# A change to a kernel

A Trainium2 kernel in Tile for eight cores. Each change is traced through the code before it is run; then its result is given, and at the end why.

## The inputs

From the reference program:

~~~python
D_MODEL = 1024
BATCH = 1
SEQ = 256
DEPTH = 2
SSM_WIDTH = D_MODEL // 2
SSM_GROUP = 16
SSM_GROUPS = SSM_WIDTH // SSM_GROUP
SSM_STATE = 64
ATTN_WIDTH = D_MODEL - SSM_WIDTH
ATTN_HEAD_DIM = 64
ATTN_HEADS = ATTN_WIDTH // (2 * ATTN_HEAD_DIM)
IN_COLS = SSM_WIDTH + 3 * ATTN_WIDTH
D_FF = 2752
N_EXPERTS = 8
TOP_K = 2
D_FF_EXPERT = 3584
N_DENSE = (DEPTH + 1) // 2
N_MOE = DEPTH // 2
Q_BLOCK = 128
NORM_EPS = 1e-6
STEP_MIN = 1e-3
STEP_MAX = 1e-1
kernel_name = "hymba_style_s5_diffattn_moe_encoder"
~~~

The reference program's inputs, by name, type and shape, before any split over the cores:

~~~text
x: bfloat16 [1, 256, 1024]
g_mix: bfloat16 [2, 1024]
w_in: bfloat16 [2, 1024, 2048]
ssm_lambda_re: bfloat16 [2, 2, 32, 64]
ssm_lambda_im: bfloat16 [2, 2, 32, 64]
ssm_log_step: bfloat16 [2, 2, 32]
ssm_b_re: bfloat16 [2, 2, 32, 64, 16]
ssm_b_im: bfloat16 [2, 2, 32, 64, 16]
ssm_c_re: bfloat16 [2, 2, 32, 16, 64]
ssm_c_im: bfloat16 [2, 2, 32, 16, 64]
ssm_d: bfloat16 [2, 512]
w_glu: bfloat16 [2, 512, 512]
b_glu: bfloat16 [2, 512]
g_ssm_out: bfloat16 [2, 512]
lambda_q1: bfloat16 [2, 64]
lambda_k1: bfloat16 [2, 64]
lambda_q2: bfloat16 [2, 64]
lambda_k2: bfloat16 [2, 64]
g_subln: bfloat16 [2, 128]
w_out: bfloat16 [2, 1024, 1024]
g_ffn: bfloat16 [2, 1024]
dense_w_gate: bfloat16 [1, 1024, 2752]
dense_w_up: bfloat16 [1, 1024, 2752]
dense_w_down: bfloat16 [1, 2752, 1024]
w_router: bfloat16 [1, 1024, 8]
b_router: bfloat16 [1, 8]
moe_w_gate: bfloat16 [1, 8, 1024, 3584]
moe_w_up: bfloat16 [1, 8, 1024, 3584]
moe_w_down: bfloat16 [1, 8, 3584, 1024]
g_final: bfloat16 [1024]
~~~

## The kernel

This version passes the check below. Parts that the changes do not touch are left out, as marked.

~~~python
import contextlib
import math
import concourse.bass as bass
from concourse import mybir
BF = mybir.dt.bfloat16
F32 = mybir.dt.float32
F16 = mybir.dt.float16
I32 = mybir.dt.int32
ALU = mybir.AluOpType
ACTF = mybir.ActivationFunctionType
AX = mybir.AxisListType
MESH = ("core_a", "core_b", "hbm")
RG = [list(range(8))]
EPS = 1e-6
NA, NB, NC_, ND = 2, 6, 2, 5
NP = NA + NB + NC_ + ND
DBG = False
DBGN = []
def input_shard_spec():
    return {
        "ssm_lambda_re": (None, None, MESH, None),
        "ssm_lambda_im": (None, None, MESH, None),
        "ssm_log_step": (None, None, MESH),
        "ssm_b_re": (None, None, MESH, None, None),
        "ssm_b_im": (None, None, MESH, None, None),
        "ssm_c_re": (None, None, MESH, None, None),
        "ssm_c_im": (None, None, MESH, None, None),
        "ssm_d": (None, MESH),
# ... lines 29 to 37 stand in the diff
    out = outs[0]
    V, S, G, T = nc.vector, nc.scalar, nc.gpsimd, nc.tensor
    pid = nc.partition_id()
    DBGN.clear()
    def dump(name, ap, shape, dt):
        if DBG:
            d = nc.dram_tensor("dbg_" + name, shape, dt)
            nc.sync.dma_start(out=d[tuple(slice(None) for _ in shape)], in_=ap)
            DBGN.append("dbg_" + name)
    st = contextlib.ExitStack()
    with st:
        cst = st.enter_context(tc.sbuf_pool(name="cst", bufs=1, side="left"))
        act = st.enter_context(tc.sbuf_pool(name="act", bufs=1, side="left"))
        act2 = act
        rga = st.enter_context(tc.sbuf_pool(name="rga", bufs=1, side="right"))
        wk = st.enter_context(tc.sbuf_pool(name="wk", bufs=2, side="left"))
        pps = st.enter_context(tc.psum_pool(name="pps", bufs=4))
        lst = st.enter_context(contextlib.ExitStack())
        ssm = lst.enter_context(tc.sbuf_pool(name="ssm", bufs=1, side="left"))
        wp = lst.enter_context(tc.sbuf_pool(name="wp", bufs=1, side="left"))
        fst = lst.enter_context(contextlib.ExitStack())
        fp = fst.enter_context(tc.sbuf_pool(name="fp", bufs=1, side="left"))
        tst = st.enter_context(contextlib.ExitStack())
        tmp_p = tst.enter_context(tc.sbuf_pool(name="tmp", bufs=1, side="right"))
        def ps():
            return pps.tile([128, 512], F32, name="ps", bufs=3)
        def pm():
            return pps.tile([128, 512], F32, name="pm", bufs=1)
        def pa():
            return pps.tile([128, 512], F32, name="pa")
        SYNC = mybir.DependencyInfo(mybir.DependencyClass.Sync, mybir.DependencyReason.DATA)
        def after(inst, prev):
            if prev is not None:
                tc.add_manual_dep(inst.ins, prev.ins.name, SYNC)
        ld = nc.sync.dma_start
        lstep = tmp_p.tile([128, 16], BF, name="lstep")
        ld(out=lstep[:], in_=ins["ssm_log_step"].rearrange("i d g -> (i d g)").unsqueeze(0).to_broadcast([128, 16]))
        lam16 = tmp_p.tile([16, 2, 2, 64], BF, name="lam16")
        for j, nm in enumerate(("ssm_lambda_re", "ssm_lambda_im")):
            ld(out=lam16[:, j], in_=ins[nm].rearrange("i d g p -> (i d g) p").unsqueeze(1).to_broadcast([16, 2, 64]))
        cn = tmp_p.tile([128, 2, 2, 64], BF, name="cn")
        for j, nm in enumerate(("ssm_c_re", "ssm_c_im")):
            ld(out=cn[:, :, j, :], in_=ins[nm].rearrange("i d g h p -> (d g h) i p"))
        braw = tmp_p.tile([16, 2, 1024], BF, name="braw")
        ld(out=braw[:, 0], in_=ins["ssm_b_re"].rearrange("i d g p h -> (i d g) (p h)"))
        ld(out=braw[:, 1], in_=ins["ssm_b_im"].rearrange("i d g p h -> (i d g) (p h)"))
        x_sb = act.tile([128, 2, 1024], BF, name="x_sb", tag="sA")
        ld(out=x_sb[:], in_=ins["x"][0].rearrange("(a p) d -> p a d", p=128))
        rowt = tmp_p.tile([50, 128], BF, name="rowt")
        ld(out=rowt[0:16], in_=ins["g_mix"].rearrange("i (k p) -> (i k) p", p=128))
        ld(out=rowt[16:32], in_=ins["g_ffn"].rearrange("i (k p) -> (i k) p", p=128))
        ld(out=rowt[32:40], in_=ins["g_final"].rearrange("(k p) -> k p", p=128))
        ld(out=rowt[40:48], in_=ins["g_ssm_out"].rearrange("i (k p) -> (i k) p", p=128))
        ld(out=rowt[48:50], in_=ins["g_subln"][:, :])
        w_u, w_qkv = [], []
        def load_win(i):
            wu = wp.tile([128, 8, 64], BF, name=f"wu{i}", tag="wu")
            wq = wp.tile([128, 8, 3, 128], BF, name=f"wq{i}", tag="wq")
            w_u.append(wu)
            w_qkv.append(wq)
            wr = ins["w_in"][i].rearrange("(k p) c -> p k c", p=128)
            first = ld(out=wu[:], in_=wr[:, :, bass.ds(pid * 64, 64)])
            for s in range(3):
                ld(out=wq[:, :, s, :], in_=wr[:, :, bass.ds((pid // 2) * 128 + 512 * (s + 1), 128)])
# ... lines 102 to 104 left out
        ld(out=d16[:], in_=ins["ssm_d"].rearrange("i (g h) -> h i g", h=16))
        lqk = tmp_p.tile([1, 4, 2, 64], BF, name="lqk")
        for j, nm in enumerate(("lambda_q1", "lambda_k1", "lambda_q2", "lambda_k2")):
            ld(out=lqk[:, j], in_=ins[nm].rearrange("(o i) d -> o i d", o=1))
        xo = tmp_p.tile([32, 1024], BF, name="xo")
        ld(out=xo[:], in_=ins["x"][0][bass.ds(pid * 32, 32), :])
        bglu = cst.tile([1, 2, 512], BF, name="bglu")
        ld(out=bglu[:], in_=ins["b_glu"].rearrange("(o i) c -> o i c", o=1))
        w_glu, w_out = [], []
        def load_wo(i, gate=None):
            w_glu.append(wp.tile([128, 4, 512], BF, name="wglu", tag="wglu"))
            w_out.append(wp.tile([128, 8, 1024], BF, name="wo", tag="wo"))
            after(ld(out=w_glu[i][:], in_=ins["w_glu"][i].rearrange("(r p) c -> p r c", p=128)), gate)
            after(ld(out=w_out[i][:, 4:8], in_=ins["w_out"][i][512:1024, :].rearrange("(r p) c -> p r c", p=128)), gate)
            after(ld(out=w_out[i][:, 0:4], in_=ins["w_out"][i][0:512, :].rearrange("(r p) c -> p r c", p=128)), gate)
        load_wo(0)
        FT = [(0, 128), (128, 128), (256, 88)]
        wfg = fp.tile([128, 8, 344], BF, name="wfg")
        wfu = fp.tile([128, 8, 344], BF, name="wfu")
        wfd = fp.tile([128, 3, 1024], BF, name="wfd")
        ld(out=wfg[:], in_=ins["dense_w_gate"][0].rearrange("(k p) c -> p k c", p=128))
        ld(out=wfu[:], in_=ins["dense_w_up"][0].rearrange("(k p) c -> p k c", p=128))
        ld(out=wfd[:, 0:2, :], in_=ins["dense_w_down"][0][0:256, :].rearrange("(k p) c -> p k c", p=128))
        ld(out=wfd[0:88, 2, :], in_=ins["dense_w_down"][0][256:344, :])
        brt = cst.tile([1, 8], BF, name="brt")
        ld(out=brt[:], in_=ins["b_router"][:, :])
# ... lines 131 to 147 stand in the diff
                wtiles.append(wload(pool, len(wtiles), f"{tag}{j}", gate))
        prefetch(rga, 0, NA, "ra")
        class InOrder:
            def __init__(self, eng):
                self.eng = eng
            def __getattr__(self, nm):
                fn = getattr(self.eng, nm)
                def call(*a, **k):
                    return tc.keep_in_program_order(fn(*a, **k))
                return call
        V, S, T, G = InOrder(nc.vector), InOrder(nc.scalar), InOrder(nc.tensor), InOrder(nc.gpsimd)
        iof = cst.tile([128, 256], F32, name="iof")
        G.iota(iof[:], [[1, 256]], base=0, channel_multiplier=0, allow_small_or_imprecise_dtypes=True)
        iop = cst.tile([128, 1], F32, name="iop")
        G.iota(iop[:], [[0, 1]], base=0, channel_multiplier=1, allow_small_or_imprecise_dtypes=True)
        NK = 50
        kv = tmp_p.tile([128, 2, NK], F32, name="kv")
# ... lines 165 to 173 left out
        ones = cst.tile([128, 128], BF, name="ones")
        V.memset(ones[:], 1.0)
        pih = cst.tile([128, 1], F32, name="pih")
        V.memset(pih[:], 1.570796)
        nhalf = cst.tile([128, 2], F32, name="nhalf")
        V.memset(nhalf[:], -0.5)
        ident = cst.tile([128, 128], BF, name="ident")
        V.tensor_scalar(out=ident[:], in0=iof[:, 0:128], scalar1=iop[:], scalar2=None, op0=ALU.is_equal)
        sg = cst.tile([128, 1], F32, name="sg")
        V.tensor_scalar(out=sg[:], in0=iop[:], scalar1=63.5, scalar2=-2.0, op0=ALU.is_gt, op1=ALU.mult)
        V.tensor_scalar(out=sg[:], in0=sg[:], scalar1=1.0, scalar2=None, op0=ALU.add)
        swp = cst.tile([128, 256], BF, name="swp")
        V.tensor_copy(swp[:, 0:128], ident[:])
        V.tensor_copy(swp[:, 128:192], ident[:, 64:128])
        V.tensor_scalar(out=swp[:, 192:256], in0=ident[:, 0:64], scalar1=-1.0, scalar2=None, op0=ALU.mult)
        ssw = swp[:, 128:256]
        kv8 = tmp_p.tile([128, 8, NK], F32, name="kv8")
        for d in range(2):
            V.tensor_copy(kv8[:, d * 4 : d * 4 + 4], kv[:, d].unsqueeze(1).to_broadcast([128, 4, NK]))
        def pow1(dst, src, n, scale):
            m = wk.tile([128, 2], F32, name="pw_m")
            nc.gpsimd.tensor_scalar(out=m[:, 0:n], in0=src, scalar1=scale, scalar2=EPS, op0=ALU.mult, op1=ALU.add)
            nc.gpsimd.tensor_tensor(out=dst, in0=m[:, 0:n], in1=nhalf[:, 0:n], op=ALU.pow)
        def spin(n, dep=None, eng=None):
            p = pm()
            eng = eng or nc.tensor
            for j in range(n):
                after(eng.matmul(p[:], ident[:], swp[:, 0:256].unsqueeze(1).to_broadcast([128, 2, 256]), start=True, stop=True), dep if j == 0 else None)
        step = tmp_p.tile([128, 16], F32, name="step")
        S.activation(step[:], lstep[:], ACTF.Exp)
        p = ps()
        for j in range(2):
            T.matmul(p[:, j * 16 : j * 16 + 16], lam16[:, j].rearrange("q d p -> q (d p)"), ident[0:16, 0:16], start=True, stop=True)
        lm = tmp_p.tile([128, 2, 16], F32, name="lm")
        V.tensor_copy(lm[:], p[:, 0:32].rearrange("p (j q) -> p j q", j=2))
        at = tmp_p.tile([128, 2, 16], F32, name="at")
        V.tensor_tensor(out=at[:, 0], in0=lm[:, 0], in1=step[:], op=ALU.mult)
        V.scalar_tensor_tensor(out=at[:, 1], in0=lm[:, 1], scalar=1.0 / (2 * math.pi), in1=step[:], op0=ALU.mult, op1=ALU.mult)
        p_b = ps()
        bv = braw[:].rearrange("q c (p h) -> q h (c p)", h=16)
        for hh in range(16):
            T.matmul(p_b[:, hh * 16 : hh * 16 + 16], bv[:, hh], ident[0:16, 0:16], start=True, stop=True)
        p_c = ps()
        for i in range(2):
            T.matmul(p_c[:, i * 128 : i * 128 + 128], cn[:, i].rearrange("q a p -> q (a p)"), ident[:], start=True, stop=True)
# ... lines 219 to 225 left out
        def ssm_tables(i, V, S, G, between=None, gate=None):
# ... lines 227 to 229 left out
            after(V.tensor_tensor(out=kt[:], in0=kv8[:], in1=at[:, 1, q0 : q0 + 8].unsqueeze(2).to_broadcast([128, 8, NK]), op=ALU.mult), gate)
            ka = tmp_p.tile([128, 8, 18], F32, name="ka")
            after(V.tensor_tensor(out=ka[:], in0=kv8[:, :, 0:18], in1=at[:, 0, q0 : q0 + 8].unsqueeze(2).to_broadcast([128, 8, 18]), op=ALU.mult), gate)
            rho = tmp_p.tile([128, 8, 18], F32, name="rho")
            S.activation(rho[:], ka[:], ACTF.Exp)
            rnd = tmp_p.tile([128, 8, NK], F32, name="rnd")
            V.tensor_scalar(out=rnd[:], in0=kt[:], scalar1=MAGIC, scalar2=MAGIC, op0=ALU.add, op1=ALU.subtract)
            V.tensor_tensor(out=kt[:], in0=kt[:], in1=rnd[:], op=ALU.subtract)
            S.activation(sn[:], kt[:], ACTF.Sin, scale=TWO_PI)
            V.scalar_tensor_tensor(out=rnd[:], in0=kt[:], scalar=-1.0, in1=kt[:], op0=ALU.mult, op1=ALU.max)
            S.activation(co[:], rnd[:], ACTF.Sin, scale=-TWO_PI, bias=pih[:])
# ... lines 241 to 244 left out
            G.tensor_copy(RD[:, 0:4], rho[:, 0:4, 8:9].to_broadcast([128, 4, 32]))
            G.tensor_copy(RD[:, 4:8], rho[:, 4:8, 0:1].to_broadcast([128, 4, 32]))
# ... lines 247 to 277 left out
        for i in range(2):
            w1_m.append(ssm.tile([128, 8, 144], F16, name=f"w1_{i}"))
            w2_m.append(ssm.tile([128, 8, 128], F16, name=f"w2_{i}"))
            win_m.append(ssm.tile([128, 8, 256], F16, name=f"win_{i}"))
            mm_m.append(ssm.tile([128, 4, 128], F16, name=f"mm_{i}"))
        bc4 = lambda t, n: t.unsqueeze(2).to_broadcast([128, 8, n, 16])
        ac4 = lambda t, n: t.unsqueeze(3).to_broadcast([128, 8, n, 16])
        def ssm_build(i, V, G, S, gate=None):
# ... lines 286 to 320 left out
        def ssm_build2(i, parts, V, gate=None):
# ... lines 322 to 324 left out
            after(V.tensor_tensor(out=w1v, in0=u1[:], in1=u2[:], op=ALU.add), gate)
            t1 = tmp_p.tile([128, 8, 8, 16], F32, name="t1")
            t1i = V.tensor_tensor(out=t1[:], in0=ac4(LA[:, :, 9:17], 8), in1=bc4(Bb1[:], 8), op=ALU.mult)
            after(t1i, gate)
            wb = tmp_p.tile([128, 8, 128], F16, name="wb")
            mk["wb"] = V.tensor_tensor(out=wb[:].rearrange("p q (j h) -> p q j h", h=16), in0=t1[:], in1=t2[:], op=ALU.subtract)
            return wb
        def ssm_w2(i, T, S, gate=None):
            w1, w2 = w1_m[i], w2_m[i]
            for d in range(2):
                p = ps()
                o = 16 if d == 0 else 0
                after(T.matmul(p[:], ssw, w1[:, d * 4 : d * 4 + 4, o : o + 128], start=True, stop=True), gate if d == 0 else None)
                S.copy(w2[:, d * 4 : d * 4 + 4, :].rearrange("p q c -> p (q c)"), p[:])
        def ssm_win(i, wb, T, S, V, gate=None):
            win = win_m[i]
            for q in range(0, 8, 2):
                p = ps()
                for r in range(2):
                    after(T.matmul(p[:, r * 256 : r * 256 + 256], wb[:, q + r], swp[:], start=True, stop=True), gate)
                dst = win[:, q : q + 2, :].rearrange("p q c -> p (q c)")
                if q % 4:
                    V.tensor_copy(dst, p[:])
                else:
                    S.copy(dst, p[:])
        def ssm_local(i, T, V, gate=None):
            w1, mm = w1_m[i], mm_m[i]
            p = pm()
            for g in range(4):
                for l in range(8):
                    c0 = g * 128 + 112 - 16 * l
                    after(T.matmul(p[:, g * 128 + 16 * l : g * 128 + 128], bpad[i][:, c0 : c0 + 128], w1[:, g, 0 : 128 - 16 * l], start=(l == 0), stop=False), gate if l == 0 else None)
                for l in range(8):
                    c0 = (4 + g) * 128 + 112 - 16 * l
                    T.matmul(p[:, g * 128 : g * 128 + 16 * l + 16], bpad[i][:, c0 : c0 + 128], w1[:, 4 + g, 128 - 16 * l : 144], start=False, stop=(l == 7))
            for g in range(4):
                V.scalar_tensor_tensor(out=mm[:, g], in0=ident[:], scalar=dsk[:, i * 4 + g : i * 4 + g + 1], in1=p[:, g * 128 : g * 128 + 128], op0=ALU.mult, op1=ALU.add)
        rs0 = cst.tile([128, 2], F32, name="rs0")
        pow1(rs0[:], ss[:], 2, 1.0 / 1024)
        S.activation(xn[:, 0], x_sb[:, 0], ACTF.Copy, scale=rs0[:, 0:1])
        S.activation(xn[:, 1], x_sb[:, 1], ACTF.Copy, scale=rs0[:, 1:2])
        p = ps()
        T.matmul(p[:, 0:50], rowt[:], ident[0:50, 0:50], start=True, stop=True)
        gvt = cst.tile([128, 50], F32, name="gvt")
# ... lines 369 to 372 left out
        for k in range(8):
            p = pa()
            for a in range(2):
                T.matmul(p[:, a * 128 : a * 128 + 128], xn[:, a, k * 128 : k * 128 + 128], ident[:], start=True, stop=True)
            S.activation(hT[:, k], p[:, 0:256], ACTF.Copy, scale=gvf[:, 0, k : k + 1])
        p_d = ps()
        T.matmul(p_d[:, 0:8], d16r[:].rearrange("p l h -> p (l h)"), d16[:].rearrange("p i g -> p (i g)"), start=True, stop=True)
        dsk = cst.tile([128, 8], F32, name="dsk")
        V.tensor_copy(dsk[:], p_d[:, 0:8])
        bsel = cst.tile([64, 4, 240], BF, name="bsel")
        nc.gpsimd.memset(bsel[:], 0.0)
        nc.gpsimd.tensor_copy(bsel[:, :, 112:128], ident[0:64, 0:64].rearrange("p (g h) -> p g h", h=16))
        V, S, G = nc.vector, nc.scalar, nc.gpsimd
        with tc.issue_after(mk["wb"].ins):
            tab = tmp_p.tile([128, 3, 8], F32, name="tab")
            V.tensor_copy(tab[:, 2], iof[:, 0:8])
            for c in range(2):
                V.memset(tab[:, 0].rearrange("p (a b) -> p a b", b=2)[:, :, c], float(c))
            for c in range(4):
                V.memset(tab[:, 1, 2 * c : 2 * c + 2], -(2.0 ** (-2.0 * (c + 1))))
            cs = cst.tile([128, 3], F32, name="cs")
            V.tensor_copy(cs[:], tab[:, :, bass.ds(pid, 1)].rearrange("p a o -> p (a o)"))
            b1 = cs[:, 0:1]
            b0t = cst.tile([128, 1], F32, name="b0t")
            V.tensor_scalar(out=b0t[:], in0=b1, scalar1=-1.0, scalar2=1.0, op0=ALU.mult, op1=ALU.add)
            relf = tmp_p.tile([128, 256], F32, name="relf")
            tqp = cst.tile([128, 1], F32, name="tqp")
            V.scalar_tensor_tensor(out=tqp[:], in0=b1, scalar=128.0, in1=iop[:], op0=ALU.mult, op1=ALU.add)
            V.tensor_scalar(out=relf[:], in0=iof[:], scalar1=tqp[:], scalar2=None, op0=ALU.subtract)
            rel = cst.tile([128, 256], BF, name="rel")
            V.scalar_tensor_tensor(out=rel[:], in0=relf[:], scalar=-1.0, in1=relf[:], op0=ALU.mult, op1=ALU.max)
            nsl = cst.tile([128, 128], BF, name="nsl")
            V.tensor_scalar(out=nsl[:], in0=ident[:], scalar1=cs[:, 1:2], scalar2=None, op0=ALU.mult)
            fsel = cst.tile([128, 8, 176], BF, name="fsel")
            G.memset(fsel[:], 0.0)
            idl = ident[:].rearrange("p (l h) -> p l h", h=16)
            V.tensor_scalar(out=fsel[:, :, 48:64], in0=idl, scalar1=b0t[:], scalar2=None, op0=ALU.mult)
            V.tensor_scalar(out=fsel[:, :, 112:128], in0=idl, scalar1=b1, scalar2=None, op0=ALU.mult)
            gsof = cst.tile([128, 2, 4], F32, name="gsof")
            V.tensor_scalar(out=gsof[:].rearrange("p i r -> p (i r)"), in0=gvt[:, 40:48], scalar1=0.5, scalar2=None, op0=ALU.mult)
            gsm = cst.tile([128, 2, 2], F32, name="gsm")
            linit = [0.8 - 0.6 * math.exp(-0.3 * i) for i in range(2)]
            for i in range(2):
                V.tensor_scalar(out=gsm[:, i, 0:1], in0=gvt[:, 48 + i : 49 + i], scalar1=b0t[:], scalar2=1.0 - linit[i], op0=ALU.mult, op1=ALU.mult)
                V.tensor_scalar(out=gsm[:, i, 1:2], in0=gvt[:, 48 + i : 49 + i], scalar1=b1, scalar2=1.0 - linit[i], op0=ALU.mult, op1=ALU.mult)
            one1 = cst.tile([1, 128], F32, name="one1")
            G.memset(one1[:], 1.0)
            epsr = cst.tile([1, 32], F32, name="epsr")
            G.memset(epsr[:], EPS)
            ones_d = cst.tile([128, 128], BF, name="ones_d")
# ... lines 423 to 430 stand in the diff
        T = nc.tensor
        def rsq(dst, src, n):
            y = wk.tile([128, 32], F32, name="nt_y")[:, 0:n]
            t = wk.tile([128, 32], F32, name="nt_t")[:, 0:n]
            V.tensor_scalar(out=y.bitcast(I32), in0=src.bitcast(I32), scalar1=-0.5, scalar2=1597463007.0, op0=ALU.mult, op1=ALU.add)
            for it in range(2):
                V.tensor_tensor(out=t, in0=y, in1=y, op=ALU.mult)
                V.scalar_tensor_tensor(out=t, in0=t, scalar=-0.5, in1=src, op0=ALU.mult, op1=ALU.mult)
                V.scalar_tensor_tensor(out=dst if it else y, in0=t, scalar=1.5, in1=y, op0=ALU.add, op1=ALU.mult)
        nlam = cst.tile([128, 2], F32, name="nlam")
        def load_lam():
            lpr = tmp_p.tile([1, 2, 2, 64], F32, name="lpr")
            for j in range(2):
                after(G.tensor_tensor(out=lpr[:, j], in0=lqk[:, 2 * j], in1=lqk[:, 2 * j + 1], op=ALU.mult), mk["kT"])
            lsm = cst.tile([1, 2, 2], F32, name="lsm")
            V.tensor_reduce(out=lsm[:], in_=lpr[:], axis=AX.X, op=ALU.add)
            lex = cst.tile([1, 4], F32, name="lex")
            S.activation(lex[:], lsm[:].rearrange("o a b -> o (a b)"), ACTF.Exp)
            lam = cst.tile([1, 2], F32, name="lam")
            V.tensor_tensor(out=lam[:], in0=lex[:, 2:4], in1=lex[:, 0:2], op=ALU.subtract)
            for i in range(2):
                V.tensor_scalar(out=lam[:, i : i + 1], in0=lam[:, i : i + 1], scalar1=-linit[i], scalar2=None, op0=ALU.add)
# ... lines 453 to 455 left out
        xT = cst.tile([128, 8, 32], F32, name="xT")
        def load_xT():
            p = pm()
            for k in range(8):
                T.matmul(p[:, k * 32 : k * 32 + 32], xo[:, k * 128 : k * 128 + 128], ident[0:32, 0:32], start=True, stop=True)
            S.copy(xT[:], p[:, 0:256].rearrange("p (k t) -> p k t", k=8))
        def norm_T(gi, name, hi_lo=False):
# ... lines 463 to 465 left out
            G.tensor_tensor(out=xg[:], in0=xT[:], in1=gvf[:, gi].unsqueeze(2).to_broadcast([128, 8, 32]), op=ALU.mult)
            p = ps()
# ... lines 468 to 472 left out
            return xg, rs[:].unsqueeze(1).to_broadcast([128, 8, 32])
        def exchange(dst, src, **kw):
            with tc.collective(replica_groups=RG, shared_outs=[dst], sems=1) as cc:
                (recv,) = cc.sems
                inc = cc.remote_dma_broadcast_einops(dst, src, remote_sem=recv, **kw)
                cc.wait_inc(recv, inc, acquire=[dst])
        def mixer(i, rhs):
            T = T0 if i == 0 else nc.tensor
            win, w1, w2, mm = win_m[i], w1_m[i], w2_m[i], mm_m[i]
            p_u = pa()
# ... lines 483 to 488 left out
            p_q = pa()
            for k in range(8):
                T.matmul(p_q[:, 0:256], w_qkv[i][:, k, 0], rhs(k), start=(k == 0), stop=(k == 7))
            p = pa()
# ... lines 493 to 498 left out
            S.copy(U[:, 1], pv[:, :, ::-1])
            if i == 0:
                ssm_win(0, wb0, T, S, V)
            p_P, p_Q = ps(), ps()
# ... lines 503 to 507 left out
            p_k = pa()
            for k in range(8):
                T.matmul(p_k[:, 0:256], w_qkv[i][:, k, 1], rhs(k), start=(k == 0), stop=(k == 7))
            p_v = pa()
# ... lines 512 to 514 left out
            S.copy(vT[:], p_v[:, 0:256])
            p_v = pa()
            for a in range(2):
                T.matmul(p_v[:, a * 128 : a * 128 + 128], vT[:, a * 128 : a * 128 + 128], ident[:], start=True, stop=True)
            kT = act.tile([128, 256], F16, name="kT")
            mk["kT"] = S.copy(kT[:], p_k[:, 0:256])
            vv = act.tile([128, 2, 128], F16, name="vv")
            S.copy(vv[:].rearrange("p a e -> p (a e)"), p_v[:, 0:256])
# ... lines 523 to 525 left out
            V.scalar_tensor_tensor(out=q2[:], in0=p_q[:, 128:256], scalar=b1, in1=qs[:], op0=ALU.mult, op1=ALU.add)
# ... lines 527 to 553 left out
            p_y = ps()
# ... lines 555 to 602 left out
            of = act.tile([128, 128], F32, name="of")
# ... lines 604 to 607 left out
            on = act.tile([128, 128], F16, name="on")
# ... lines 609 to 686 left out
        for fi, (f0, fn) in enumerate(FT):
            pg = ps()
# ... lines 689 to 692 left out
            pu = ps()
            for k in range(8):
                T.matmul(pu[0:fn, 0:256], wfu[:, k, f0 : f0 + fn], H0v[:, :, k], start=(k == 0), stop=(k == 7))
            tg = wk.tile([128, 256], F32, name="tg")
            S.activation(tg[0:fn], pg[0:fn, 0:256], ACTF.Tanh, scale=0.5)
            V.scalar_tensor_tensor(out=tg[0:fn], in0=tg[0:fn], scalar=1.0, in1=pg[0:fn, 0:256], op0=ALU.add, op1=ALU.mult)
            V.scalar_tensor_tensor(out=ff[0:fn, fi], in0=tg[0:fn], scalar=0.5, in1=pu[0:fn, 0:256], op0=ALU.mult, op1=ALU.mult)
        load_wo(1, mk["ff"])
        parts1 = ssm_build(1, V, G, S, mk["ff"])
        snd0 = act.tile([128, 8, 8, 32], F16, name="snd0", tag="sB")
        for dp in range(4):
            pd = ps()
            for r in range(2):
                dt = dp * 2 + r
                for fi, (f0, fn) in enumerate(FT):
                    T.matmul(pd[:, r * 256 : r * 256 + 256], wfd[0:fn, fi, dt * 128 : dt * 128 + 128], ff[0:fn, fi], start=(fi == 0), stop=(fi == 2))
            src = pd[:].rearrange("p (d s t) -> p s d t", d=2, s=8)
            dst = snd0[:, :, dp * 2 : dp * 2 + 2, :]
            if dp % 2:
                g_sn = V.tensor_copy(dst, src)
            else:
                S.copy(dst, src)
# ... lines 715 to 728 left out
        rgb = st.enter_context(tc.sbuf_pool(name="rgb", bufs=1, side="right", reuse_waits="tile"))
        H1v = H1[:].rearrange("p r (k t) -> p r k t", k=8)
        mixer(1, lambda k: H1v[:, :, k])
        rgc = st.enter_context(tc.sbuf_pool(name="rgc", bufs=1, side="right", reuse_waits="tile"))
# ... lines 733 to 737 left out
        hf = act2.tile([128, 8, 32], F32, name="hf")
        V.tensor_tensor(out=hf[:], in0=xg[:], in1=rsb, op=ALU.mult)
        ms = act2.tile([128, 256], F16, name="ms")
        extk = act2.tile([1, 3], F32, name="extk")
        for j, m in enumerate((127.0, 255.0, 511.0)):
            G.memset(extk[:, j : j + 1], m)
        gs = act2.tile([128, 64], F16, name="gs")
        hhi = ms[:, 0:256].rearrange("p (k t) -> p k t", k=8)
        S.copy(hhi, hf[:])
        hlo = act2.tile([128, 8, 32], F16, name="hlo")
        V.tensor_tensor(out=hlo[:], in0=hf[:], in1=hhi, op=ALU.subtract)
        p = ps()
        T.matmul(p[0:32, 0:8], ones[0:1, 0:32], brt[:], start=True, stop=False)
# ... lines 751 to 754 left out
        lg = act2.tile([32, 8], F32, name="lg")
        V.tensor_copy(lg[:], p[0:32, 0:8])
        mx8 = act2.tile([32, 8], F32, name="mx8")
        V.max(mx8[:], lg[:])
        nm1 = act2.tile([32, 1], F32, name="nm1")
        V.tensor_scalar(out=nm1[:], in0=mx8[:, 0:1], scalar1=-1.0, scalar2=None, op0=ALU.mult)
        el = act2.tile([32, 8], F32, name="el")
        S.activation(el[:], lg[:], ACTF.Exp, bias=nm1[:])
        gt = act2.tile([32, 8], F32, name="gt")
        gsum = act2.tile([32, 1], F32, name="gsum")
        V.scalar_tensor_tensor(out=gt[:], in0=lg[:], scalar=mx8[:, 1:2], in1=el[:], op0=ALU.is_ge, op1=ALU.mult, accum_out=gsum[:])
        V.reciprocal(gsum[:], gsum[:])
        V.tensor_scalar(out=gt[:], in0=gt[:], scalar1=gsum[:], scalar2=None, op0=ALU.mult)
        idf = act2.tile([32, 32], F32, name="idf")
        G.tensor_copy(idf[:], ident[0:32, 0:32])
        p = ps()
# ... lines 771 to 773 left out
        V.tensor_tensor(out=gs[0:8, 32:64], in0=p[0:8, 0:32], in1=gs[0:8, 0:32], op=ALU.subtract)
        lag = act2.tile([8, 32], F16, name="lag")
        V.tensor_copy(lag[:], gs[0:8, 32:64])
        mk["gs"] = V.tensor_copy(lag[:], lag[:])
        prefetch(rgc, 1, NC_ - 1, "rc", mk["gs"])
        lst.close()
        mwk = st.enter_context(tc.sbuf_pool(name="mwk", bufs=1, side="left", reuse_waits="tile"))
        rgs = st.enter_context(contextlib.ExitStack())
        rgd = rgs.enter_context(tc.sbuf_pool(name="rgd", bufs=1, side="right", reuse_waits="tile"))
        H2 = act2.tile([128, 8, 256], F16, name="H2")
        Gx = act2.tile([128, 8, 64], F16, name="Gx")
        with tc.collective(replica_groups=RG, shared_outs=[H2[:], Gx[:]], sems=2) as cc:
            rh, rg = cc.sems
            n_h = cc.remote_dma_broadcast_einops(H2[:], ms[:], remote_sem=rh, repeat="R p f -> S p R f")
            n_g = cc.remote_dma_broadcast_einops(Gx[:], gs[:], remote_sem=rg, repeat="R p f -> S p R f")
            cc.wait_inc(rh, n_h, acquire=[H2[:]])
            cc.wait_inc(rg, n_g, acquire=[Gx[:]])
        H2v = H2[:].rearrange("p r (k t) -> p r k t", k=8)
        gall = act2.tile([8, 2, 8, 32], F16, name="gall")
        mk["h2"] = V.tensor_copy(gall[:], Gx[0:8].rearrange("e r (h t) -> e h r t", h=2))
        prefetch(rgd, 0, ND, "rd", mk["gs"])
# ... lines 795 to 826 stand in the diff
            for kk in range(2):
                p = W4[2 * a + kk]
                for k in range(4):
                    T.matmul(p[:, k * 128 : k * 128 + 128], H2c[:, kk * 4 + k, a * 4 : a * 4 + 4].rearrange("p r t -> p (r t)"), ident[:], start=True, stop=True)
                if kk:
                    V.tensor_copy(htk[:, a, kk * 512 : kk * 512 + 512], p[:])
                else:
                    S.copy(htk[:, a, kk * 512 : kk * 512 + 512], p[:])
        snd1 = act2.tile([128, 8, 8, 32], F16, name="snd1", tag="sC")
        def wtile(n):
            if n < NP:
# ... lines 838 to 945 stand in the diff
        finp = st.enter_context(tc.sbuf_pool(name="finp", bufs=1, side="right", reuse_waits="tile"))
        xg, rsb = norm_T(4, "fin")
        fo = finp.tile([128, 8, 32], F16, name="fo")
        V.tensor_tensor(out=fo[:], in0=xg[:], in1=rsb, op=ALU.mult)
        fr = finp.tile([32, 1024], BF, name="fr")
        for kk in range(2):
            p = ps()
            for k in range(4):
                T.matmul(p[0:32, k * 128 : k * 128 + 128], fo[:, kk * 4 + k], ident[:], start=True, stop=True)
            if kk:
                V.tensor_copy(fr[:, 512:1024], p[0:32, :])
            else:
                S.copy(fr[:, 0:512], p[0:32, :])
        fa = finp.tile([32, 8, 1024], BF, name="fa")
        exchange(fa[:], fr[:], repeat="R p f -> S p R f")
        nc.sync.dma_start(out=out[0].rearrange("(r p) d -> p r d", p=32), in_=fa[:])
~~~

## The check

Each version is built for the chip and then run in the instruction-level simulator with its race detector on. The run must end, and the outputs must be finite and agree with the reference within bounds. A version can fail by a data race, a semaphore race, a deadlock, NaN or inf, wrong values, a read of memory that it has not written, or a refusal by the build. The simulator fills memory that was never written with NaN and refuses most reads of bytes that still belong to an earlier tile. Tile gives a tile its slot at its first write; tiles of one tag take their slots in the order in which the code first writes them, while other ready work may be reordered; a deadlock over slots is found when the kernel is built.

## Change 1, to the kernel above

~~~diff
--- before.py
+++ after.py
@@ -29,9 +29,9 @@
         "dense_w_gate": (None, None, MESH),
         "dense_w_up": (None, None, MESH),
         "dense_w_down": (None, MESH, None),
-        "moe_w_gate": (None, MESH, None, None),
-        "moe_w_up": (None, MESH, None, None),
-        "moe_w_down": (None, MESH, None, None),
+        "moe_w_gate": (None, ("core_a", "core_b"), None, "hbm"),
+        "moe_w_up": (None, ("core_a", "core_b"), None, "hbm"),
+        "moe_w_down": (None, ("core_a", "core_b"), "hbm", None),
     }
 def kernel(tc, ins, outs):
     nc = tc.nc
@@ -131,17 +131,24 @@
         wrt = cst.tile([128, 8, 8], BF, name="wrt")
         ld(out=wrt[:], in_=ins["w_router"][0].rearrange("(k p) e -> p k e", p=128))
         mk = {}
-        wge = ins["moe_w_gate"][0, 0].rearrange("(k p) f -> p k f", p=128)
-        wue = ins["moe_w_up"][0, 0].rearrange("(k p) f -> p k f", p=128)
-        wde = ins["moe_w_down"][0, 0].rearrange("(k p) f -> p k f", p=128)
+        wge = [ins["moe_w_gate"][0, e].rearrange("(k p) f -> p k f", p=128) for e in range(2)]
+        wue = [ins["moe_w_up"][0, e].rearrange("(k p) f -> p k f", p=128) for e in range(2)]
+        wde = [ins["moe_w_down"][0, e].rearrange("(k p) f -> p k f", p=128) for e in range(2)]
         wtiles = []
-        def wsrc(n):
-            fg = n // 3
-            return (wge[:, :, fg * 512 : fg * 512 + 512], wue[:, :, fg * 512 : fg * 512 + 512], wde[:, fg * 4 : fg * 4 + 4, :])[n % 3]
+        def wparts(fg):
+            if fg == 3:
+                return [(0, 1, 0, 6), (1, 1, 1, 0)]
+            return [(0, 2, fg // 4, 2 * fg - 7 * (fg // 4))]
         def wload(pool, n, tag, gate=None):
             t = pool.tile([128, 4096], BF, name=f"we{n}", tag=tag)
-            v = t[:].rearrange("p (k c) -> p k c", k=(8, 8, 4)[n % 3])
-            after(ld(out=v, in_=wsrc(n)), gate)
+            fg, m = n // 3, n % 3
+            v = t[:].rearrange("p (k c) -> p k c", k=(8, 8, 4)[m])
+            for h, hn, e, l in wparts(fg):
+                if m < 2:
+                    d = ld(out=v[:, :, h * 256 : (h + hn) * 256], in_=(wge, wue)[m][e][:, :, l * 256 : (l + hn) * 256])
+                else:
+                    d = ld(out=v[:, h * 2 : (h + hn) * 2, :], in_=wde[e][:, l * 2 : (l + hn) * 2, :])
+                after(d, gate)
             return v
         def prefetch(pool, j0, cnt, tag, gate=None):
             for j in range(j0, j0 + cnt):
@@ -423,8 +430,11 @@
             G.memset(ones_d[:], 1.0 / 1024)
             ones_g = cst.tile([128, 128], BF, name="ones_g")
             G.memset(ones_g[:], 1.0 / 2048)
-            onehot = cst.tile([8, 1], BF, name="onehot")
-            V.tensor_scalar(out=onehot[:], in0=iop[0:8], scalar1=cs[0:8, 2:3], scalar2=None, op0=ALU.is_equal)
+            onehot = cst.tile([8, 2], BF, name="onehot")
+            ebase = cst.tile([8, 1], F32, name="ebase")
+            V.tensor_tensor(out=ebase[:], in0=cs[0:8, 2:3], in1=cs[0:8, 0:1], op=ALU.subtract)
+            for e in range(2):
+                V.tensor_scalar(out=onehot[:, e : e + 1], in0=iop[0:8], scalar1=ebase[:], scalar2=float(e), op0=ALU.subtract, op1=ALU.is_equal)
             tri = cst.tile([128, 128], BF, name="tri")
             V.tensor_scalar(out=tri[:], in0=iof[:, 0:128], scalar1=iop[:], scalar2=None, op0=ALU.is_gt)
         T0 = T
@@ -795,32 +805,37 @@
         p = ps()
         for a in range(2):
             for h in range(2):
-                T.matmul(p[:, a : a + 1], gall[:, h, a * 4 : a * 4 + 4].rearrange("e r t -> e (r t)"), onehot[:], start=(h == 0), stop=(h == 1))
-        gown = act2.tile([128, 2], F32, name="gown")
-        V.tensor_copy(gown[:], p[:, 0:2])
-        s01 = act2.tile([128, 2], BF, name="s01")
-        V.tensor_scalar(out=s01[:], in0=gown[:], scalar1=0.0, scalar2=None, op0=ALU.is_gt)
-        ghl = act2.tile([128, 2, 2], F16, name="ghl")
+                T.matmul(p[:, a * 2 : a * 2 + 2], gall[:, h, a * 4 : a * 4 + 4].rearrange("e r t -> e (r t)"), onehot[:], start=(h == 0), stop=(h == 1))
+        gown = act2.tile([128, 4], F32, name="gown")
+        V.tensor_copy(gown[:], p[:, 0:4])
+        s01 = act2.tile([128, 4], BF, name="s01")
+        V.tensor_scalar(out=s01[:], in0=p[:, 0:4], scalar1=0.0, scalar2=None, op0=ALU.is_gt)
+        p = ps()
+        T.matmul(p[:, 4:6], ones[:], s01[:, 0:2], start=True, stop=False)
+        T.matmul(p[:, 4:6], ones[:], s01[:, 2:4], start=False, stop=True)
+        T.matmul(p[:, 0:2], tri[:], s01[:, 0:2], start=True, stop=True)
+        T.matmul(p[:, 2:4], ones[:], s01[:, 0:2], start=True, stop=False)
+        T.matmul(p[:, 2:4], tri[:], s01[:, 2:4], start=False, stop=True)
+        ext_n = act2.tile([1, 2], I32, name="ext_n")
+        V.tensor_scalar(out=ext_n[:], in0=p[0:1, 4:6], scalar1=16.0, scalar2=None, op0=ALU.max)
+        posm = act2.tile([128, 4], F32, name="posm")
+        V.scalar_tensor_tensor(out=posm[:], in0=s01[:], scalar=-4096.0, in1=p[:, 0:4], op0=ALU.mult, op1=ALU.add)
+        V.tensor_scalar(out=posm[:], in0=posm[:], scalar1=4096.0, scalar2=None, op0=ALU.add)
+        sel = mwk.tile([128, 2, 2, 256], BF, name="sel")
+        for e in range(2):
+            for a in range(2):
+                V.tensor_scalar(out=sel[:, e, a], in0=iof[:], scalar1=posm[:, a * 2 + e : a * 2 + e + 1], scalar2=None, op0=ALU.is_equal)
+        ghl = act2.tile([128, 4, 2], F16, name="ghl")
         V.tensor_copy(ghl[:, :, 0], gown[:])
         V.tensor_tensor(out=ghl[:, :, 1], in0=gown[:], in1=ghl[:, :, 0], op=ALU.subtract)
-        p = ps()
-        T.matmul(p[:, 0:1], tri[:], s01[:, 0:1], start=True, stop=True)
-        T.matmul(p[:, 1:2], ones[:], s01[:, 0:1], start=True, stop=False)
-        T.matmul(p[:, 1:2], tri[:], s01[:, 1:2], start=False, stop=True)
-        T.matmul(p[:, 2:3], ones[:], s01[:, 0:1], start=True, stop=False)
-        T.matmul(p[:, 2:3], ones[:], s01[:, 1:2], start=False, stop=True)
-        posm = act2.tile([128, 2], F32, name="posm")
-        V.scalar_tensor_tensor(out=posm[:], in0=s01[:], scalar=-4096.0, in1=p[:, 0:2], op0=ALU.mult, op1=ALU.add)
-        V.tensor_scalar(out=posm[:], in0=posm[:], scalar1=4096.0, scalar2=None, op0=ALU.add)
         ext_f = act2.tile([1, 4], F32, name="ext_f")
-        V.tensor_scalar(out=ext_f[:, 0:1], in0=p[0:1, 2:3], scalar1=16.0, scalar2=None, op0=ALU.max)
-        V.scalar_tensor_tensor(out=ext_f[:, 1:4], in0=p[0:1, 2:3].to_broadcast([1, 3]), scalar=128.5, in1=extk[:], op0=ALU.is_gt, op1=ALU.mult)
-        V.tensor_scalar(out=ext_f[:, 1:4], in0=ext_f[:, 1:4], scalar1=1.0, scalar2=None, op0=ALU.add)
-        ext = act2.tile([1, 4], I32, name="ext")
-        V.tensor_copy(ext[:], ext_f[:])
+        V.tensor_reduce(out=ext_f[:, 3:4], in_=p[0:1, 4:6], axis=AX.X, op=ALU.max)
+        V.scalar_tensor_tensor(out=ext_f[:, 0:3], in0=ext_f[:, 3:4].to_broadcast([1, 3]), scalar=128.5, in1=extk[:], op0=ALU.is_gt, op1=ALU.mult)
+        ext_m = act2.tile([1, 3], I32, name="ext_m")
+        V.tensor_scalar(out=ext_m[:], in0=ext_f[:, 0:3], scalar1=1.0, scalar2=None, op0=ALU.add)
         H2c = act2.tile([128, 8, 8, 32], F16, name="H2c", tag="sA")
-        V.tensor_copy(H2c[:, 0:4], H2v[:, :, 0:4].rearrange("p r k t -> p k r t"))
-        S.copy(H2c[:, 4:8], H2v[:, :, 4:8].rearrange("p r k t -> p k r t"))
+        V.tensor_copy(H2c[:, 0:6], H2v[:, :, 0:6].rearrange("p r k t -> p k r t"))
+        S.copy(H2c[:, 6:8], H2v[:, :, 6:8].rearrange("p r k t -> p k r t"))
         htk = act2.tile([128, 2, 1024], F16, name="htk", tag="sB")
         W4 = [ps(), ps(), ps(), pm()]
         for a in range(2):
@@ -838,108 +853,140 @@
                 return wtiles[n]
             j = (n - NP) % (NA + NB)
             return wload(rga, n, f"ra{j}") if j < NA else wload(rgb, n, f"rb{j - NA}")
+        T, V, S = InOrder(nc.tensor), InOrder(nc.vector), InOrder(nc.scalar)
         sh = {}
-        for key, eng, engt, cols in (("T", nc.tensor, mybir.EngineType.PE, (0, 1, 2)), ("V", nc.vector, mybir.EngineType.DVE, (3,)), ("S", nc.scalar, mybir.EngineType.Activation, (3,))):
-            for c in cols:
-                lim = (256, 128, 256, 512)[c]
-                val = nc.values_load(ext[0:1, c : c + 1], engines=[engt], min_val=1, max_val=lim)
-                sh[key, c] = eng.shape_register(c + 1)
-                sh[key, c, "i"] = eng.move_shape([sh[key, c]], [[(1, val), (1, 1), (1, 1), (1, 1)]])
+        def extent(key, c, src, lim):
+            eng, engt = {"T": (nc.tensor, mybir.EngineType.PE), "V": (nc.vector, mybir.EngineType.DVE), "S": (nc.scalar, mybir.EngineType.Activation)}[key]
+            val = nc.values_load(src, engines=[engt], min_val=1, max_val=lim, skip_runtime_bounds_check_because="a count of at most 256 tokens, raised to 16, or one of two constants")
+            sh[key, c] = eng.shape_register(c + 1)
+            sh[key, c, "i"] = eng.move_shape([sh[key, c]], [[(1, val), (1, 1), (1, 1), (1, 1)]])
+        for e in range(2):
+            extent("T", e, ext_n[0:1, e : e + 1], 256)
         def dyn(ap, key, c):
             return ap.shape_from_register(sh[key, c])
         NOSYNC = mybir.DependencyInfo(mybir.DependencyClass.NoSync, mybir.DependencyReason.DATA)
         def follow(inst, prev):
             tc.add_manual_dep(inst.ins, prev.ins.name, NOSYNC)
         def mm(c, out, lhsT, rhs, **kw):
-            inst = nc.tensor.matmul(dyn(out, "T", c), lhsT, dyn(rhs, "T", c), **kw)
+            inst = T.matmul(dyn(out, "T", c), lhsT, dyn(rhs, "T", c), **kw)
             follow(inst, sh["T", c, "i"])
             return inst
-        sel = mwk.tile([128, 2, 256], BF, name="sel")
-        for a in range(2):
-            V.tensor_scalar(out=sel[:, a], in0=iof[:], scalar1=posm[:, a : a + 1], scalar2=None, op0=ALU.is_equal)
-        hg = mwk.tile([128, 8, 256], BF, name="hg")
-        for k0 in range(0, 8, 2):
-            p = W4[k0 // 2]
-            for k in range(2):
-                for a in range(2):
-                    mm(0, p[:, k * 256 : k * 256 + 256], htk[:, a, (k0 + k) * 128 : (k0 + k) * 128 + 128], sel[:, a], start=(a == 0), stop=(a == 1))
-            dst = hg[:, k0 : k0 + 2].rearrange("p k n -> p (k n)")
-            if k0 % 4:
-                V.tensor_copy(dst, p[:])
-            else:
-                S.copy(dst, p[:])
-        selT = mwk.tile([128, 2, 256], BF, name="selT")
-        gsl = mwk.tile([128, 2], F32, name="gsl")
-        def token_side():
+        hg = mwk.tile([128, 2, 8, 256], BF, name="hg")
+        selT = mwk.tile([128, 2, 2, 256], BF, name="selT")
+        gsl = mwk.tile([128, 2, 2], F32, name="gsl")
+        ysl = []
+        def gather(e):
+            for k0 in range(0, 8, 2):
+                p = W4[k0 // 2]
+                for k in range(2):
+                    for a in range(2):
+                        mm(e, p[:, k * 256 : k * 256 + 256], htk[:, a, (k0 + k) * 128 : (k0 + k) * 128 + 128], sel[:, e, a], start=(a == 0), stop=(a == 1))
+                dst = hg[:, e, k0 : k0 + 2].rearrange("p k n -> p (k n)")
+                if k0 % 4:
+                    V.tensor_copy(dst, p[:])
+                else:
+                    S.copy(dst, p[:])
+        def token_side(e):
             for b in range(2):
                 p = W4[2 * b]
                 for a in range(2):
-                    T.matmul(p[:, a * 128 : a * 128 + 128], sel[:, a, b * 128 : b * 128 + 128], ident[:], start=True, stop=True)
+                    T.matmul(p[:, a * 128 : a * 128 + 128], sel[:, e, a, b * 128 : b * 128 + 128], ident[:], start=True, stop=True)
                 for a in range(2):
-                    T.matmul(p[:, 256:258], sel[:, a, b * 128 : b * 128 + 128], ghl[:, a], start=(a == 0), stop=(a == 1))
-                V.tensor_copy(selT[:, b], p[:, 0:256])
-                V.tensor_reduce(out=gsl[:, b : b + 1], in_=p[:, 256:258], axis=AX.X, op=ALU.add)
-        p_y = [pa() for _ in range(4)]
-        for p in p_y:
-            V.memset(p[:], 0.0)
-        for fg in range(7):
-            wg, wu, wd = (wtile(3 * fg + j) for j in range(3))
-            am = mwk.tile([128, 4, 256], BF, name="am", tag="am", bufs=2)
-            for h in range(2):
-                pg, pu = W4[2 * h], W4[2 * h + 1]
-                for w, pp in ((wg, pg), (wu, pu)):
-                    for f in range(2):
-                        for k in range(8):
-                            mm(0, pp[:, f * 256 : f * 256 + 256], w[:, k, (h * 2 + f) * 128 : (h * 2 + f) * 128 + 128], hg[:, k], start=(k == 0), stop=(k == 7))
-                tg = mwk.tile([128, 512], F32, name="tgm", tag="tgm", bufs=2)
-                S.activation(tg[:], pg[:], ACTF.Tanh, scale=0.5)
-                V.scalar_tensor_tensor(out=tg[:], in0=tg[:], scalar=1.0, in1=pg[:], op0=ALU.add, op1=ALU.mult)
-                V.scalar_tensor_tensor(out=am[:, h * 2 : h * 2 + 2].rearrange("p f n -> p (f n)"), in0=tg[:], scalar=0.5, in1=pu[:], op0=ALU.mult, op1=ALU.mult)
+                    T.matmul(p[:, 256:258], sel[:, e, a, b * 128 : b * 128 + 128], ghl[:, a * 2 + e], start=(a == 0), stop=(a == 1))
+                V.tensor_copy(selT[:, e, b], p[:, 0:256])
+                V.tensor_reduce(out=gsl[:, e, b : b + 1], in_=p[:, 256:258], axis=AX.X, op=ALU.add)
+        def to_slots(e, yT):
+            for b in range(2):
+                for h in range(2):
+                    p = W4[2 * b + h]
+                    for d in range(4):
+                        o, l = p[:, d * 128 : d * 128 + 128], yT[:, h * 4 + d, b * 128 : b * 128 + 128]
+                        if b:
+                            mm(2, o, l, ident[:], start=True, stop=True)
+                        else:
+                            T.matmul(o, l, ident[:], start=True, stop=True)
+                    dst, src, sc = ysl[e][:, b, h * 512 : h * 512 + 512], p[:], gsl[:, e, b : b + 1]
+                    key = "S" if h else "V"
+                    if b:
+                        dst, src = dyn(dst, key, 4), dyn(src, key, 4)
+                    if h:
+                        i_ = S.activation(dst, src, ACTF.Copy, scale=sc)
+                    else:
+                        i_ = V.tensor_scalar(out=dst, in0=src, scalar1=sc, scalar2=None, op0=ALU.mult)
+                    if b:
+                        follow(i_, sh[key, 4, "i"])
+        def up(q):
+            e, l, fg, h = q // 7, q % 7, q // 2, q % 2
+            if h == 0:
+                tiles[fg] = [wtile(3 * fg + j) for j in range(3)]
+            if l == 0:
+                p_ys.append([pa() for _ in range(4)])
+                for p in p_ys[e]:
+                    V.memset(p[:], 0.0)
+            pg, pu = W4[2 * h], W4[2 * h + 1]
+            for w, pp in zip(tiles[fg], (pg, pu)):
+                for f in range(2):
+                    for k in range(8):
+                        mm(e, pp[:, f * 256 : f * 256 + 256], w[:, k, (h * 2 + f) * 128 : (h * 2 + f) * 128 + 128], hg[:, e, k], start=(k == 0), stop=(k == 7))
+            tg = mwk.tile([128, 512], F32, name="tgm", tag="tgm", bufs=2)
+            S.activation(tg[:], pg[:], ACTF.Silu)
+            am = mwk.tile([128, 2, 256], BF, name="am", tag="am", bufs=3)
+            V.tensor_tensor(out=am[:].rearrange("p f n -> p (f n)"), in0=tg[:], in1=pu[:], op=ALU.mult)
+            return am
+        def down(q, am):
+            e, l, fg, h = q // 7, q % 7, q // 2, q % 2
+            wd, p_y = tiles[fg][2], p_ys[e]
             for dt in range(8):
-                for f in range(4):
-                    mm(0, p_y[dt // 2][:, (dt % 2) * 256 : (dt % 2) * 256 + 256], wd[:, f, dt * 128 : dt * 128 + 128], am[:, f], start=False, stop=(fg == 6 and f == 3), skip_group_check=True)
-            if fg == 0:
-                token_side()
-        ysl = mwk.tile([128, 2, 1024], F16, name="ysl")
-        nc.gpsimd.memset(ysl[:], 0.0)
-        yT = mwk.tile([128, 8, 256], F16, name="yT")
-        for j, p in enumerate(p_y):
-            dst = yT[:, j * 2 : j * 2 + 2].rearrange("p d n -> p (d n)")
-            if j % 2:
-                V.tensor_copy(dst, p[:])
-            else:
-                S.copy(dst, p[:])
-        for b in range(2):
-            for h in range(2):
-                p = W4[2 * b + h]
-                for d in range(4):
-                    o, l = p[:, d * 128 : d * 128 + 128], yT[:, h * 4 + d, b * 128 : b * 128 + 128]
-                    if b:
-                        mm(1, o, l, ident[:], start=True, stop=True)
-                    else:
-                        T.matmul(o, l, ident[:], start=True, stop=True)
-                dst, src, sc = ysl[:, b, h * 512 : h * 512 + 512], p[:], gsl[:, b : b + 1]
-                if b:
-                    key = "S" if h else "V"
-                    dst, src = dyn(dst, key, 3), dyn(src, key, 3)
-                if h:
-                    i_ = S.activation(dst, src, ACTF.Copy, scale=sc)
+                for f in range(2):
+                    mm(e, p_y[dt // 2][:, (dt % 2) * 256 : (dt % 2) * 256 + 256], wd[:, h * 2 + f, dt * 128 : dt * 128 + 128], am[:, f], start=False, stop=(l == 6 and f == 1), skip_group_check=True)
+            if l < 6:
+                return None
+            yT = act2.tile([128, 8, 256], F16, name="yT", tag="sA")
+            for j, p in enumerate(p_y):
+                dst = yT[:, j * 2 : j * 2 + 2].rearrange("p d n -> p (d n)")
+                if j % 2:
+                    V.tensor_copy(dst, p[:])
                 else:
-                    i_ = V.tensor_scalar(out=dst, in0=src, scalar1=sc, scalar2=None, op0=ALU.mult)
-                if b:
-                    follow(i_, sh[key, 3, "i"])
+                    S.copy(dst, p[:])
+            return yT
+        tiles, p_ys, ams, yTs = {}, [], {}, {}
+        gather(0)
+        for q in range(15):
+            if q < 14:
+                ams[q] = up(q)
+            if q:
+                yTs[q - 1] = down(q - 1, ams[q - 1])
+            if q == 1:
+                gather(1)
+                for tag in ("H2", "sB"):
+                    ysl.append(act2.tile([128, 2, 1024], F16, name="ysl", tag=tag))
+                    nc.gpsimd.memset(ysl[-1][:, 1], 0.0)
+            elif q == 3:
+                token_side(0)
+                token_side(1)
+                extent("T", 2, ext_m[0:1, 0:1], 128)
+                extent("T", 3, ext_m[0:1, 1:2], 256)
+                extent("V", 4, ext_m[0:1, 2:3], 512)
+                extent("S", 4, ext_m[0:1, 2:3], 512)
+            elif q == 9:
+                to_slots(0, yTs[6])
+        to_slots(1, yTs[13])
         for dp in range(4):
             pd = W4[dp]
             for r in range(2):
                 dt = dp * 2 + r
-                T.matmul(pd[:, r * 256 : r * 256 + 256], ysl[:, 0, dt * 128 : dt * 128 + 128], selT[:, 0], start=True, stop=False)
-                mm(2, pd[:, r * 256 : r * 256 + 256], ysl[:, 1, dt * 128 : dt * 128 + 128], selT[:, 1], start=False, stop=True)
+                o, c0 = pd[:, r * 256 : r * 256 + 256], dt * 128
+                T.matmul(o, ysl[0][:, 0, c0 : c0 + 128], selT[:, 0, 0], start=True, stop=False)
+                mm(3, o, ysl[0][:, 1, c0 : c0 + 128], selT[:, 0, 1], start=False, stop=False)
+                T.matmul(o, ysl[1][:, 0, c0 : c0 + 128], selT[:, 1, 0], start=False, stop=False)
+                mm(3, o, ysl[1][:, 1, c0 : c0 + 128], selT[:, 1, 1], start=False, stop=True)
             src = pd[:].rearrange("p (d s t) -> p s d t", d=2, s=8)
             dst = snd1[:, :, dp * 2 : dp * 2 + 2, :]
             if dp % 2:
                 V.tensor_copy(dst, src)
             else:
                 S.copy(dst, src)
+        T, V, S = nc.tensor, nc.vector, nc.scalar
         reduce_add(act2, snd1[:].rearrange("p s d t -> p s (d t)"), "rv0")
         dump("x3", xT[:], [128, 8, 32], F32)
         rgs.close()
~~~

### Trace

1. The hunks, in order.
- Shard spec: the expert dim goes over core_a and core_b, and the d_ff dim over "hbm".
- `wparts`/`wload`: source slices for the 21 weight tiles. The tags `ra`/`rb`/`rc`/`rd` and the 4096-element size are unchanged, but fg 3 takes two DMAs per tile.
- `onehot` becomes [8, 2], with a new `ebase`.
- Routing: `gown`, `s01`, `posm` become [128, 4]; `ext` is split into `ext_n` and `ext_m`; `sel` is [128, 2, 2, 256]; the `H2c` copy is split 6/2.
- Expert section: V, S, T become `InOrder`. There are two experts, 14 half-groups `q`, and `up`/`down` skewed by one. `yT` takes tag "sA", `ysl` takes "H2" and "sB", and `p_ys` takes two sets of four `pa` banks.

2. Do the shards and weight slices agree? With 4 expert shards each core holds 2 experts, and d_ff is 3584/2 = 1792 = 7 units of 256. Two experts make 14 units, or 7 tiles of two units.
- fg 0: (0, 2, 0, 0).
- fg 3: unit 6 of expert 0 into half 0, unit 0 of expert 1 into half 1.
- fg 4: l = 8 - 7 = 1. fg 6: l = 12 - 7 = 5, units 5 and 6.
- Down rows: `l * 2` reaches 10 to 13 of 14 blocks.

`up` uses e = q // 7 and fg = q // 2: q = 6 is (0, fg 3, h 0) and q = 7 is (1, fg 3, h 1). All of it lines up.

3. Does `onehot` pick this core's experts? `cs[:, 2]` is pid, since `tab[:, 2]` copies `iof[:, 0:8]`. `cs[:, 0]` is pid % 2. So `ebase` is 0, 2, 4 or 6, and column e marks row ebase + e. The mesh order puts hbm last, and the existing use of `pid // 2` for heads matches that pairing. Both cores of a pair apply the full gate to half of d_ff, and `reduce_add` follows. The arithmetic is consistent.

4. Are the small PSUM groups sound? In the second `p`, columns 4:6 open with start=True and close, then 0:2 does, then 2:4. No group is open when the next start clears the bank's bits, and the Trainium skill's PSUM page says such a start clears bits and not data. Columns 4:6 therefore stay readable for `ext_n` and `ext_f`. `s01` reads one PSUM input and writes SBUF. Positions: half 0 uses `tri`, and half 1 adds the total of half 0. Correct.

5. Are the extents right? `ext_n` is max(count, 16), per expert. `ext_f[:, 3:4]` is the larger count. Columns 0:3 become 1, or 128, 256, 512, matching `extk` + 1 and limits 128, 256, 512. `ext_m` is written before the q == 3 loads. With counts of 128 or less, `ysl[:, 1]` stays zero from the GpSimd memset apart from written columns, and `selT[:, e, 1]` is zero. No unwritten byte is read there: `ysl[:, 0]` is written whole by `to_slots` with b = 0.

6. Do the reused SBUF tags hold? "H2": 8·256·2 = 4096 B, and `ysl` is 2·1024·2 = 4096 B. "sB" was `htk`, whose last reader is `gather(1)`, called just before the `ysl` allocation at q == 1. "sA" was `H2c`, read only by the transposes into `htk` as printed. The first `yT` is written in `down(6)` and read in `to_slots(0, yTs[6])` at q == 9, before `down(13)` at q == 14 writes the second. These orders close.

In `mwk`, sel 2048, hg 8192, selT 2048, tgm 4096 and am 3072 come to less than the former contents, as `ysl` and `yT` moved out.

7. Do `am` and the W4 banks work under the skew? `am` has 3 slots. At trip q the new one is `am(q)` while `am(q-1)` is still unread; two are live, so it closes. W4 holds three `ps` and one `pm`. They are persistent tiles, rewritten only after their readers in program order, so they need no new slot.

8. How many `pa` banks exist? `pps` has `bufs=4`; `ps` takes 3, `pm` takes 1, and `pa` has no bufs argument, hence 4. That is all 8 banks of 2 KiB. The old code allocated `p_y` once; now `p_ys` gets four at q = 0 and four more at q = 7. When are the first four released?

Trip 0: `up(0)` has l == 0, and V memsets four `pa` tiles. They take the four slots the mixer freed. Trip 1: `up(1)`, then `down(0)` accumulates into `p_ys[0]`. Trip 3 is the same with q = 3 and q - 1 = 2. Nothing blocks through trip 6, where `down(5)` has l = 5 and returns None.

9. Trip 7, in program order. `up(7)` runs first: e = 1, l = 0, so
`p_ys.append([pa() for _ in range(4)])`
`for p in p_ys[e]: V.memset(p[:], 0.0)`.
Only after `up(7)` comes `down(6)`, which has l = 6. It issues the last matmuls into `p_ys[0]`, and then for j = 0..3 the copies to `yT`: j = 0 and 2 on S, j = 1 and 3 by `V.tensor_copy(dst, p[:])`. The old tiles are live until those copies, since a slot is freed only after every accessor of its tile.

10. Can V reorder around this? `up` and `down` refer to the kernel's variable V, rebound by `T, V, S = InOrder(nc.tensor), InOrder(nc.vector), InOrder(nc.scalar)` before the loop and restored only after it. So the memsets and copies all go through `keep_in_program_order`, and on V the four memsets precede the two copies.

Could the slots still be found one at a time? PE can run `up(7)` into W4 and then `down(6)`, because `am(6)` was produced by V in trip 6. S can run the Silu of trip 7 and then copies j = 0 and j = 2. That frees two of the four slots at most, even when any freed slot may serve any new tile. The first two memsets may therefore proceed. The third needs the slot of old tile 1 or 3, whose last reader is V's copy j = 1 or j = 3, and that copy stands behind the third memset on V. No other tag can lend a bank. This is a cycle: memset waits for release, release waits for copy, copy waits for memset.

11. Could the second set be satisfied by an earlier release? `down(6)` both writes and reads all four of `p_ys[0]` through `wd, p_y = tiles[fg][2], p_ys[e]` with e = 0, so no tile of the old set ends before trip 7. The cycle does not depend on data or on token counts.

12. Weighing. Routing, slicing, extents and SBUF tags close as traced. The `pa` slots do not: four banks, eight tiles with overlapping lives, and V's kept order putting the new first writes ahead of the last reads of the old ones. This arises on every schedule that honours `InOrder`, and a cycle over slots would be found while the kernel is built, ahead of any run. The forecast is a deadlock over the `pa` slots at trip 7. The remaining doubt is whether `keep_in_program_order` binds as strictly as its name says.

Verdict before the run: it deadlocks (chance of passing: 6 in 100).

### Result

The version deadlocked.

~~~text
concourse.bass_interp.DeadlockException: Deadlock detected!
Tile pa_2297 (needed by I-2301, InstMemset from kernel.py::163) is waiting for a slot of tag 'pa' (without tag= or offset=, a tile's tag is its name) of pool 'pps' (bufs=4); all of that tag's slots are held by pa_1868, pa_1870, pa_2295, pa_2296.
If the tiles on a line above must be live at the same time, raise bufs= for their tag or give some of them another tag.
Core 0, ins I-2302, InstMemset from kernel.py::163 deadlocked waiting for instruction I-2301, InstMemset from kernel.py::163 to start in instruction I-2302
Core 0, ins I-2338, InstTensorTensor from kernel.py::163 deadlocked waiting for instruction I-2302, InstMemset from kernel.py::163 to start in instruction I-2338
Core 0, ins I-2398, InstMatmult from kernel.py::163 deadlocked waiting for ins
~~~

## Trying a fix

Steps 9 and 10 found this fault. pa_2297 is the third new tile and I-2301 its memset; I-2302 is the fourth, kept behind it. pa_1868 and pa_1870 are old tiles awaiting V's copies, while pa_2295 and pa_2296 are the first two new ones. The set belongs in `down`, its only user.

~~~diff
--- before.py
+++ after.py
@@ -920,8 +920,4 @@
             if h == 0:
                 tiles[fg] = [wtile(3 * fg + j) for j in range(3)]
-            if l == 0:
-                p_ys.append([pa() for _ in range(4)])
-                for p in p_ys[e]:
-                    V.memset(p[:], 0.0)
             pg, pu = W4[2 * h], W4[2 * h + 1]
             for w, pp in zip(tiles[fg], (pg, pu)):
@@ -936,4 +932,8 @@
         def down(q, am):
             e, l, fg, h = q // 7, q % 7, q // 2, q % 2
+            if l == 0:
+                p_ys.append([pa() for _ in range(4)])
+                for p in p_ys[e]:
+                    V.memset(p[:], 0.0)
             wd, p_y = tiles[fg][2], p_ys[e]
             for dt in range(8):
~~~

The second set is now first written in `down(7)`, on trip 8, after the copies of `down(6)` on trip 7 have been placed on V and S. Those copies wait only for matmuls already issued, so all four slots come free before the memsets. The first set moves to `down(0)`, still ahead of its matmuls. PSUM stays at 8 banks. What remains is a fault that the deadlock hid, in the extents or the reused SBUF tags; neither shows one when recounted. Chance of passing: 82 in 100.

The patched version passed the check.

The run confirms that moving the allocation and memsets into `down` removes the deadlock and that no second fault hid behind it; the patched version was not run on a chip. It cures the fault and keeps the whole change. It gives up early zeroing: `down(7)` must wait for memsets placed on V behind the work of `up(8)`. The second set could also be zeroed at the end of `down(6)`, straight after the `yT` copies.

## Why change 1 failed

The deciding rule comes from the message and from the code's `keep_in_program_order`: a tile waits at its first write for a slot of its tag, and a slot comes free only after the last use of the tile in it, so where no other slot of the tag can come free and both stand on one engine kept in order, that last use must stand ahead of the new first write. The change put the second set's memsets ahead of V's copies j = 1 and j = 3 out of the first set. Before the change `p_y` was allocated and zeroed once, before its loop, and no second set ever asked for the slots.

On a chip. The build stops while the instructions are being ordered, so no program exists and nothing reaches a chip.

The trace in hindsight. Steps 8 to 10 decided it, and they hold. Step 10 predicted that the third memset would be the blocked one, with two new tiles and two old ones holding the tag, and the message shows that. The doubt in step 12, whether `keep_in_program_order` binds strictly, is settled by I-2338, the tensor_tensor of `up(7)`, waiting for the fourth memset to start although it shares no tile with it. The fourth memset's wait for the third would not show this alone, since tiles of one tag are first written in code order anyway. "the four slots the mixer freed" in step 8 rests partly on mixer lines left out; the holders listed agree with it. Steps 2 to 7 found no other fault, and the patched version, which keeps the lines they cover, passed.

To carry over. When a loop is skewed so that one stage's work is issued before the previous stage drains, compare the tag's slot count with the tiles alive across the boundary. Then check whether a new tile's first write is placed, on an engine kept in program order, ahead of that same engine's last use of the old tiles, or ahead of work that the last use on another engine waits for.
